# A change to a kernel

A Trainium2 kernel in Tile for eight cores. Each change is traced through the code before it is run; then its result is given, and at the end why.

## The inputs

From the reference program:

~~~python
D_MODEL = 1024
BATCH = 1
SEQ = 2048
DEPTH = 1
D_MIX = D_MODEL
A_HEADS = 4
A_HEAD_DIM = 128
A_WIDTH = A_HEADS * A_HEAD_DIM
SGU_CHUNK = 128
B_HEADS = 4
B_HEAD_V = 128
B_HEAD_K = 64
B_WIDTH_V = B_HEADS * B_HEAD_V
B_WIDTH_K = B_HEADS * B_HEAD_K
GATE_RANK = 16
GATE_TAU = 16.0
GLA_CHUNK = 64
OFF_U = 0
OFF_V = OFF_U + A_WIDTH
OFF_Q = OFF_V + A_WIDTH
OFF_K = OFF_Q + B_WIDTH_K
OFF_BV = OFF_K + B_WIDTH_K
OFF_G = OFF_BV + B_WIDTH_V
OFF_LR = OFF_G + B_WIDTH_V
D_IN = OFF_LR + GATE_RANK
D_FF = 2816
CONV_K = 3
EPS = 1e-6
kernel_name = "hybrid_sgu_gla_convffn_block"
_first_inputs = setup_float32
_narrow_inputs = setup_float32
~~~

The reference program's inputs, by name, type and shape, before any split over the cores:

~~~text
x: bfloat16 [1, 2048, 1024]
norm_mix_pre: bfloat16 [1, 1024]
w_in: bfloat16 [1, 1024, 2576]
sgu_ln_g: bfloat16 [1, 512]
sgu_ln_b: bfloat16 [1, 512]
sgu_w_s: bfloat16 [1, 4, 128, 128]
sgu_b: bfloat16 [1, 4, 128]
gla_w_gk: bfloat16 [1, 16, 256]
gla_b_gk: bfloat16 [1, 256]
gla_norm_g: bfloat16 [1, 128]
w_out: bfloat16 [1, 1024, 1024]
norm_mix_post: bfloat16 [1, 1024]
norm_ffn_pre: bfloat16 [1, 1024]
w_up: bfloat16 [1, 1024, 5632]
conv_w: bfloat16 [1, 3, 5632]
conv_b: bfloat16 [1, 5632]
w_down: bfloat16 [1, 2816, 1024]
norm_ffn_post: bfloat16 [1, 1024]
~~~

## The kernel

This version passes the check below. Parts that the changes do not touch are left out, as marked.

~~~python
import numpy as np
import concourse.bass as bass
import concourse.tile as tile
from concourse import mybir
from concourse.libnrt import (
    TRN2_NUM_CORES_PER_NODE,
    PhysicalAddress,
    get_dma_mask_from_physical,
    logical_to_physical_core_id,
)
BF = mybir.dt.bfloat16
F32 = mybir.dt.float32
I32 = mybir.dt.int32
ALU = mybir.AluOpType
AF = mybir.ActivationFunctionType
AX = mybir.AxisListType
ET = mybir.EngineType
NT = 2
P = 128
D = 1024
KO = 8
DFF = 2816
FT = 22
EPS = 1e-6
NW = 11
BIG = 1e18
NF = 3
def input_shard_spec():
    return {"x": (None, ("core_a", "core_b", "hbm"), None)}
def kernel(tc, ins, outs):
    nc = tc.nc
    PE, V, S, G, SY = nc.tensor, nc.vector, nc.scalar, nc.gpsimd, nc.sync
    groups = [list(range(8))]
    ins = {k: v[tuple([slice(None)] * len(v.shape))] for k, v in ins.items()}
    x_in = ins["x"][0]
    w_in = ins["w_in"][0].rearrange("(ko p) c -> p ko c", p=P)
# ... lines 37 to 48 left out
    with ExitStack() as es:
        cpool = es.enter_context(tc.sbuf_pool(name="const", bufs=1))
        wpool = es.enter_context(tc.sbuf_pool(name="w", bufs=NW))
        kpool = es.enter_context(tc.sbuf_pool(name="keep", bufs=1))
        pspool = es.enter_context(tc.psum_pool(name="ps", bufs=8))
        def ps(dt=F32, shape=(P, 512), nm="ps"):
            return pspool.tile(list(shape), dt, tag="ps", name=nm)
        es.enter_context(tc.manual_schedule(engines=None))
        x = kpool.tile([P, NT, D], BF, name="x")
        r0 = cpool.tile([16, P], BF, name="r0")
        wgk = cpool.tile([17, 256], BF, name="wgk")
        lrw = cpool.tile([P, KO, 16], BF, name="lrw")
        SY.dma_start(out=x[:, 0, :], in_=x_in[0:P, :])
        S.dma_start(out=r0[0:8, :], in_=ins["norm_mix_pre"][0].rearrange("(a b) -> a b", b=P))
        SY.dma_start(out=x[:, 1, :], in_=x_in[P:2 * P, :])
        S.dma_start(out=r0[8:16, :], in_=ins["norm_ffn_pre"][0].rearrange("(a b) -> a b", b=P))
        SY.dma_start(out=lrw[:], in_=w_in[:, :, 2560:2576])
# ... lines 66 to 74 left out
        wt = {}
        def load(i, after=None):
            kind, a = chunks[i]
            tl = wpool.tile([P, 4096], BF, tag="w", name=f"w{i}")
            dm = []
            if kind == "in":
                v = tl[:].rearrange("p (k c) -> p k c", k=8)
                n = 256 if i == 0 else 512
                for c in ((256, 0) if i == 0 else (0,)):
                    dm.append(SY.dma_start(out=v[:, :, c:c + n], in_=w_in[:, :, a + c:a + c + n]))
            elif kind == "out":
                v = tl[:].rearrange("p (k c) -> p k c", k=4)
                dm.append(SY.dma_start(out=v, in_=w_out[:, a:a + 4, :]))
            elif kind == "up":
                v = tl[:].rearrange("p (k h c) -> p k h c", k=8, h=2)
                for h in range(2):
                    dm.append(SY.dma_start(out=v[:, :, h, :],
                                           in_=w_up[:, :, h * DFF + a * 256:h * DFF + (a + 1) * 256]))
            else:
                n = min(4, FT - 4 * a)
                v = tl[:].rearrange("p (k c) -> p k c", k=4)
                dm.append(SY.dma_start(out=v[:, 0:n, :], in_=w_dn[:, 4 * a:4 * a + n, :]))
            wt[i] = v
            if after is not None:
                tc.add_manual_dep(dm[0].ins, after.ins.name,
                                  mybir.DependencyInfo(mybir.DependencyClass.Sync, mybir.DependencyReason.DATA),
                                  reason="the exchange goes ahead of this load")
        load(0)
        SY.dma_start(out=wgk[0:16, :], in_=ins["gla_w_gk"][0])
        SY.dma_start(out=wgk[16:17, :], in_=ins["gla_b_gk"])
        load(1)
        ws = cpool.tile([P, 4, P], BF, name="ws")
        SY.dma_start(out=ws[:], in_=ins["sgu_w_s"][0].rearrange("h t s -> t h s"))
        lng = cpool.tile([P, 512], BF, name="lng")
        SY.dma_start(out=lng[:], in_=ins["sgu_ln_g"].partition_broadcast(P))
        lnb = cpool.tile([P, 512], BF, name="lnb")
        SY.dma_start(out=lnb[:], in_=ins["sgu_ln_b"].partition_broadcast(P))
        load(2)
        pid = SY.partition_id()
        prev_s = cpool.tile([P, 24], F32, name="prev_s")
        SY.dma_start(out=prev_s[:], in_=prev_d[bass.ds(pid, 1), :, :].rearrange("o p f -> (o p) f"))
        load(3)
        bs = cpool.tile([1, 512], BF, name="bs")
        SY.dma_start(out=bs[:], in_=ins["sgu_b"].rearrange("o h t -> o (h t)"))
        gng = cpool.tile([1, P], BF, name="gng")
        SY.dma_start(out=gng[:], in_=ins["gla_norm_g"])
        cw = ins["conv_w"][0].rearrange("i (f c) -> i f c", c=P)
        r1 = cpool.tile([88, P], BF, name="r1")
        SY.dma_start(out=r1[:], in_=ins["conv_w"][0, 0:2, :].rearrange("i (f c) -> (i f) c", c=P))
        r2 = cpool.tile([88, P], BF, name="r2")
        SY.dma_start(out=r2[0:44, :], in_=cw[2])
        SY.dma_start(out=r2[44:88, :], in_=ins["conv_b"][0].rearrange("(f c) -> f c", c=P))
        load(4)
        epsc = cpool.tile([P, 1], F32, name="epsc")
        V.memset(epsc[:], EPS)
        ones_f = cpool.tile([P, P], BF, name="ones_f")
        V.memset(ones_f[:], 1.0)
        onesr = cpool.tile([P, P], F32, name="onesr")
        V.memset(onesr[:], 1.0)
        sp0 = cpool.tile([P, 1], F32, name="sp0")
        S.activation(sp0[:], epsc[:], AF.Softplus)
        ident = cpool.tile([P, P], BF, name="ident")
        G.affine_select(out=ident[:], in_=ones_f[:], pattern=[[-1, P]], compare_op=ALU.is_equal,
                        fill=0.0, base=0, channel_multiplier=1)
        nhalf = cpool.tile([P, 4], F32, name="nhalf")
        G.memset(nhalf[:], -0.5)
        lrT = cpool.tile([17, NT * P], BF, name="lrT")
        G.memset(lrT[:], 1.0)
        tri = cpool.tile([P, P], BF, name="tri")
        G.affine_select(out=tri[:], in_=ones_f[:], pattern=[[1, P]], compare_op=ALU.is_ge,
                        fill=0.0, base=0, channel_multiplier=-1)
        ea = es.enter_context(ExitStack())
        apool = ea.enter_context(tc.sbuf_pool(name="act", bufs=1))
        spool = ea.enter_context(tc.sbuf_pool(name="small", bufs=2))
        attnT = [apool.tile([P, 4, P], BF, name=f"attnT{t}") for t in range(NT)]
        uab = apool.tile([P, 2, 256], BF, name="uab")
        sinb = apool.tile([P, 2, 256], BF, name="sinb")
        rec = kpool.tile([P, 8, 130], I32, name="rec")
        recb = rec[:].bitcast(BF)
        hal = kpool.tile([P, 8, KO], I32, name="hal")
# ... lines 155 to 157 left out
        def keep_warm(n, dst):
            for _ in range(n):
                PE.matmul(dst[:, 0:P], ones_f[:], ones_f[:], start=True, stop=True)
        gcol = cpool.tile([P, 16], F32, name="gcol")
        gpre = gcol[:, 0:8]
        gffn = gcol[:, 8:16]
        hT = apool.tile([P, KO, NT * P], BF, name="hT")
        msx = kpool.tile([P, NT], F32, name="msx")
        xtp = {}
        def x_transpose(t):
            for g, (lo, hi) in enumerate(((0, 5), (5, 8))):
                tp = ps(BF, (P, 1024), f"xT{t}{g}")
                xtp[t, g] = tp[:].rearrange("p (k c) -> p k c", k=8)
                for k in range(lo, hi):
                    PE.transpose(xtp[t, g][:, k, :], x[:, t, k * P:(k + 1) * P], ident[:])
        def x_sq(t):
            junk = spool.tile([P, D], BF, tag="junk", name=f"junk{t}", bufs=1)
            S.activation(junk[:], x[:, t, :], AF.Square, scale=1.0 / 32, accum_out=msx[:, t:t + 1])
# ... lines 176 to 191 left out
        msxe = kpool.tile([P, NT], F32, name="msxe")
        V.tensor_scalar(msxe[:], msx[:], EPS, None, ALU.add)
        msx4 = kpool.tile([P, NT], F32, name="msx4")
        V.tensor_scalar(msx4[:], msxe[:], 4.0, None, ALU.mult)
        rs = kpool.tile([P, NT], F32, name="rs")
        G.tensor_tensor(rs[:], msxe[:], nhalf[:, 0:NT], ALU.pow)
        dg = spool.tile([P, NT, P], F32, name="dg", bufs=1)
        for t in range(NT):
            V.tensor_scalar(dg[:, t, :], ident[:], rs[:, t:t + 1], None, ALU.mult)
        rsh = kpool.tile([P, NT], F32, name="rsh")
# ... lines 202 to 213 left out
        def qk(dst, m, off):
            for k in range(KO):
                PE.matmul(dst[:, m * 256:(m + 1) * 256], wqk[:, k, off + m * P:off + (m + 1) * P], hT[:, k, :],
                          start=k == 0, stop=k == KO - 1)
# ... lines 218 to 221 left out
        rsb = apool.tile([P, 256], F32, name="rsb")
# ... lines 223 to 229 left out
        gk = apool.tile([P, NT, 256], BF, name="gk")
        S.activation(gk[:].rearrange("p t f -> p (t f)"), pg[:], AF.Softplus, scale=-1.0)
        S.activation(sp0[:], gk[:, 0, 0:1], AF.Exp, scale=-1.0)
        kT = apool.tile([P, 4, P], BF, name="kT")
# ... lines 234 to 242 left out
        bT = apool.tile([P, 4, P], F32, name="bT")
        V.tensor_copy(bT[:].rearrange("p a i -> p (a i)"), pb[:])
        nb = apool.tile([P, 6], F32, name="nb")
# ... lines 246 to 248 left out
        ed = apool.tile([P, 6, P], BF, name="ed")
# ... lines 250 to 252 left out
        pd = apool.tile([P, 4], F32, name="pd")
        pay = apool.tile([P, 130], I32, name="pay")
# ... lines 255 to 258 left out
        qT = apool.tile([P, 4, P], BF, name="qT")
        V.scalar_tensor_tensor(qT[:].rearrange("p (m t) i -> p m (t i)", m=2),
                               pq[:].rearrange("p (m n) -> p m n", m=2), 0.125, rsb2, ALU.mult, ALU.mult)
        kdT = apool.tile([P, 6, P], BF, name="kdT")
# ... lines 263 to 266 left out
        for b in range(4):
            n = 32 * (b + 1)
            dk = spool.tile([P, 4, n], F32, tag=f"dk{b}", name=f"dk{b}", bufs=1)
            G.tensor_tensor(dk[:], bT[:, :, 0:n], cen[:, :, b, 15:16].to_broadcast([P, 4, n]), ALU.subtract)
            dks.append(dk)
        vb = apool.tile([P, NT, 512], BF, name="vb")
        pkd = ps(BF, (P, 1024), "pkd")
        kd = apool.tile([P, 6, P], BF, name="kd")
        def vb_mm(t):
            pv = ps(nm=f"pv{t}")
            for k in range(KO):
                PE.matmul(pv[:], hT[:, k, t * P:(t + 1) * P], wt[1][:, k, :], start=k == 0, stop=k == KO - 1)
            S.activation(vb[:, t, :], pv[:], AF.Copy, scale=rs[:, t:t + 1])
# ... lines 280 to 284 left out
        dq = apool.tile([P, 4, P], F32, name="dq")
# ... lines 286 to 288 left out
        eb = apool.tile([P, 4, P], BF, name="eb")
# ... lines 290 to 294 left out
        va = apool.tile([P, NT, 512], BF, name="va")
        pva = [None, None]
        def va_mm(t, lo, hi):
            if lo == 0:
                pva[t] = ps(nm=f"pva{t}")
            for k in range(lo, hi):
                PE.matmul(pva[t][:], hT[:, k, t * P:(t + 1) * P], wt[2][:, k, :], start=k == 0, stop=k == KO - 1)
        qi = apool.tile([P, 4, P], BF, name="qi")
        V.tensor_tensor(qi[:], qT[:], eb[:], ALU.mult)
        qg = apool.tile([P, 2, P], BF, name="qg")
        for m in range(2):
            G.tensor_scalar(qg[:, m, :], qi[:, 2 * m + 1, :], pd[:, 2 * m:2 * m + 1], None, ALU.mult)
        qc = apool.tile([P, 4, P], BF, name="qc")
        V.scalar_tensor_tensor(qc[:], dq[:], BIG, qT[:], ALU.min, ALU.mult)
        kc = [apool.tile([P, 4, 32 * (b + 1)], BF, name=f"kc{b}") for b in range(4)]
        def kc_op(b):
            V.scalar_tensor_tensor(kc[b][:], dks[b][:], BIG, kT[:, :, 0:32 * (b + 1)], ALU.min, ALU.mult)
# ... lines 312 to 322 left out
        def head_of(t_, s):
            return t_[s * 64:(s + 1) * 64, :].rearrange("p (m s v) -> p m s v", m=2, s=2)[:, :, s, :]
# ... lines 325 to 329 left out
        load(5, after=sent1)
        load(6)
        load(7)
        gpost = cpool.tile([P, D], BF, name="gpost")
        SY.dma_start(out=gpost[:], in_=ins["norm_mix_post"].partition_broadcast(P))
        gfpost = cpool.tile([P, D], BF, name="gfpost")
        SY.dma_start(out=gfpost[:], in_=ins["norm_ffn_post"].partition_broadcast(P))
        for i in range(8, NW):
            load(i)
        S.activation(dks[3][:], dks[3][:], AF.Exp, scale=1.0 / 16)
        for s in range(2):
            S.activation(uab[s * 64:(s + 1) * 64, :, s * P:(s + 1) * P], head_of(pU, s), AF.Copy)
        S.activation(sp0[:], dks[3][:, 0, 0:1], AF.Gelu)
        for b in range(4):
            kc_op(b)
        cwT = cpool.tile([P, 2, 88], F32, name="cwT")
        pc = ps(BF, (P, 1024), "pc")
        for i, r in enumerate((r1, r2)):
            PE.transpose(pc[:, i * 88:(i + 1) * 88], r[:], ident[0:88, 0:88])
        PE.transpose(pc[:, 176:177], gng[:], ident[0:1, 0:1])
        V.tensor_copy(cwT[:].rearrange("p a f -> p (a f)"), pc[:, 0:176])
        gngc = cpool.tile([P, 1], F32, name="gngc")
        V.tensor_copy(gngc[:], pc[:, 176:177])
        pws = ps(BF, (P, 1024), "pws")
        wsT = cpool.tile([P, 4, P], BF, name="wsT")
        for h in range(4):
            PE.transpose(pws[:, h * P:(h + 1) * P], ws[:, h, :], ident[:])
        V.tensor_tensor(wsT[:], pws[:, 0:512].rearrange("p (h t) -> p h t", h=4),
                        tri[:].unsqueeze(1).to_broadcast([P, 4, P]), ALU.mult)
        vgs, vst = {}, {}
        def va_gelu(t):
            vgs[t] = spool.tile([P, 512], F32, tag="vg", name=f"vg{t}", bufs=3)
            vs = vst[t] = spool.tile([P, 4], F32, tag="vs", name=f"vs{t}")
            S.activation(vgs[t][:], pva[t][:], AF.Gelu, scale=rs[:, t:t + 1], accum_out=vs[:, 0:1])
            V.tensor_scalar(vs[:, 1:2], vs[:, 0:1], -1.0 / 512, None, ALU.mult)
            vj = spool.tile([P, 512], BF, tag="vj", name=f"vj{t}", bufs=1)
            S.activation(vj[:], vgs[t][:], AF.Square, bias=vs[:, 1:2], accum_out=vs[:, 2:3])
        def va_norm(t):
            vs = vst[t]
            V.tensor_scalar(vs[:, 2:3], vs[:, 2:3], 1.0 / 512, EPS, ALU.mult, ALU.add)
            G.tensor_tensor(vs[:, 3:4], vs[:, 2:3], nhalf[:, 0:1], ALU.pow)
        vos = {}
        def va_out(t):
            vs = vst[t]
            vn = spool.tile([P, 512], BF, tag="vn", name=f"vn{t}", bufs=2)
            V.tensor_scalar(vn[:], vgs[t][:], vs[:, 1:2], vs[:, 3:4], ALU.add, ALU.mult)
            vo = vos[t] = spool.tile([P, 512], BF, tag="vo", name=f"vo{t}", bufs=2)
            V.tensor_tensor(vo[:], vn[:], lng[:], ALU.mult)
        def va_add(t):
            V.tensor_tensor(va[:, t, :], vos[t][:], lnb[:], ALU.add)
        uT = apool.tile([P, NT, 4, P], BF, name="uT")
        pus, us = {}, {}
        def u_mm(t):
            pus[t] = ps(nm=f"puT{t}")
            for m in range(4):
                for k in range(KO):
                    PE.matmul(pus[t][:, m * P:(m + 1) * P], wt[3][:, k, m * P:(m + 1) * P],
                              hT[:, k, t * P:(t + 1) * P], start=k == 0, stop=k == KO - 1)
        def u_gelu(t):
            us[t] = spool.tile([P, 4, P], F32, tag="vg", name=f"us{t}", bufs=3)
            V.tensor_tensor(us[t][:], pus[t][:].rearrange("p (m i) -> p m i", m=4),
                            rsb[:, t * P:(t + 1) * P].unsqueeze(1).to_broadcast([P, 4, P]), ALU.mult)
            S.activation(uT[:, t, :, :], us[t][:], AF.Gelu)
        pavs = {}
        def attn_mm(t):
            pavs[t] = [ps(nm=f"pa{t}{s}")[:, 0:256].rearrange("p (m i) -> p m i", m=2) for s in range(2)]
            for b in range(4):
                n = 32 * (b + 1)
                for m in range(2):
                    for s in range(2):
                        pr = slice(s * 64, (s + 1) * 64)
                        PE.matmul(pavs[t][s][0:n, m, 32 * b:32 * b + 32], kc[b][pr, 2 * m + t, :],
                                  qc[pr, 2 * m + t, 32 * b:32 * b + 32], start=True, stop=True)
        def attn_mask(t, pieces=range(8)):
            av = attnT[t][:].rearrange("p (m s) i -> p m s i", s=2)
            for b, s in ((i // 2, i % 2) for i in pieces):
                    n = 32 * (b + 1)
                    V.tensor_tensor(av[0:n, :, s, 32 * b:32 * b + 32], pavs[t][s][0:n, :, 32 * b:32 * b + 32],
                                    tri[0:n, 32 * b:32 * b + 32].unsqueeze(1).to_broadcast([n, 2, 32]), ALU.mult)
        sg = apool.tile([P, NT, 512], BF, name="sg")
        pgos, ths = {}, {}
        def g_mm(t, lo, hi):
            if lo == 0:
                pgos[t] = ps(nm=f"pgo{t}")
            for k in range(lo, hi):
                PE.matmul(pgos[t][:], hT[:, k, t * P:(t + 1) * P], wt[4][:, k, :], start=k == 0, stop=k == KO - 1)
        def g_tanh(t):
            ths[t] = spool.tile([P, 512], F32, tag="vg", name=f"th{t}", bufs=3)
            S.activation(ths[t][:], pgos[t][:], AF.Tanh, scale=rsh[:, t:t + 1])
        def g_gate(t):
            V.scalar_tensor_tensor(sg[:, t, :], ths[t][:], 1.0, pgos[t][:], ALU.add, ALU.mult)
        oT = apool.tile([P, KO, NT * P], BF, name="oT")
        pzs, pos, orr, obs = {}, {}, {}, {}
        def z_mm(t):
            pz = pzs[t] = ps(nm=f"pz{t}")
            PE.matmul(pz[:], ones_f[0:1, :], bs[0:1, :], start=True, stop=False)
            for h in range(4):
                PE.matmul(pz[:, h * P:(h + 1) * P], va[:, t, h * P:(h + 1) * P], wsT[:, h, :], start=False, stop=h == 3)
        def z_out(t):
            V.tensor_tensor(oT[:, 0:4, t * P:(t + 1) * P], pzs[t][:].rearrange("p (h i) -> p h i", h=4),
                            uT[:, t, :, :], ALU.mult)
        def po_mm(t):
            po = pos[t] = ps(nm=f"po{t}")
            for h in range(4):
                PE.matmul(po[:, h * P:(h + 1) * P], attnT[t][:, h, :], vb[:, t, h * P:(h + 1) * P],
                          start=h == 0, stop=False)
            for m in range(2):
                dst = po[:, m * 256:(m + 1) * 256]
                if t == 1:
                    PE.matmul(dst, qi[:, 2 * m + 1, :], uab[:, m, :], start=False, stop=False)
                    PE.matmul(dst, qg[:, m, :], sinb[:, m, :], start=False, stop=m == 1)
                else:
                    PE.matmul(dst, qi[:, 2 * m, :], sinb[:, m, :], start=False, stop=m == 1)
        def po_norm(t):
            oss = spool.tile([P, 4], F32, tag="oss", name=f"oss{t}")
            for h in range(4):
                osq = spool.tile([P, P], BF, tag="osq", name=f"osq{t}{h}")
                S.activation(osq[:], pos[t][:, h * P:(h + 1) * P], AF.Square, scale=128 ** -0.5, accum_out=oss[:, h:h + 1])
            oa = spool.tile([P, 4], F32, tag="oa", name=f"oa{t}")
            orr[t] = spool.tile([P, 4], F32, tag="orr", name=f"orr{t}")
            V.tensor_scalar(oa[:], oss[:], EPS, msx4[:, t:t + 1], ALU.add, ALU.mult)
            G.tensor_tensor(orr[t][:], oa[:], nhalf[:], ALU.pow)
        def gla_ob(t):
            o1 = spool.tile([P, 512], BF, tag="o1", name=f"o1{t}")
            for h in range(4):
                S.activation(o1[:, h * P:(h + 1) * P], pos[t][:, h * P:(h + 1) * P], AF.Copy, scale=orr[t][:, h:h + 1])
            ob = obs[t] = spool.tile([P, 512], BF, tag="ob", name=f"ob{t}", bufs=2)
            V.tensor_tensor(ob[:], o1[:], sg[:, t, :], ALU.mult)
        pots = {}
        def pot_alloc(t):
            pots[t] = ps(BF, (P, 1024), f"pot{t}")
        def gla_tail(t):
            for h in range(4):
                PE.transpose(pots[t][:, h * P:(h + 1) * P], obs[t][:, h * P:(h + 1) * P], ident[:])
            for q in range(2):
                S.activation(oT[:, 4 + 2 * q:6 + 2 * q, t * P:(t + 1) * P],
                             pots[t][:, q * 256:(q + 1) * 256].rearrange("p (h i) -> p h i", h=2), AF.Copy, scale=gngc[:])
        x1 = kpool.tile([P, NT, D], F32, name="x1")
        m2 = kpool.tile([P, NT, D], BF, name="m2")
        h2T = kpool.tile([P, KO, 2 + NT * P], BF, name="h2T")
        pm = {0: [None, None], 1: [None, None]}
        def out_mm(t, half, n):
            if half == 0:
                pm[t][n] = ps(nm=f"pm{t}{n}")
            for k in range(4):
                PE.matmul(pm[t][n][:], oT[:, 4 * half + k, t * P:(t + 1) * P], wt[5 + half][:, k, n * 512:(n + 1) * 512],
                          start=half == 0 and k == 0, stop=half == 1 and k == 3)
        mn = [kpool.tile([P, 16], F32, name=f"mn{t}") for t in range(NT)]
        dgs = [[kpool.tile([P, P], BF, name=f"dg{t}{i}") for i in range(2)] for t in range(NT)]
        def mix_sq(t, n):
            jj = spool.tile([P, 512], BF, tag="jj", name=f"j{t}{n}", bufs=1)
            S.activation(jj[:], pm[t][n][:], AF.Square, scale=1.0 / 32, accum_out=mn[t][:, n:n + 1])
        def mix_r(t):
            a = mn[t]
            V.scalar_tensor_tensor(a[:, 2:3], a[:, 0:1], EPS, a[:, 1:2], ALU.add, ALU.add)
            G.tensor_tensor(a[:, 3:4], a[:, 2:3], nhalf[:, 0:1], ALU.pow)
        def mix_m2(t, n):
            c = slice(n * 512, (n + 1) * 512)
            V.tensor_tensor(m2[:, t, c], pm[t][n][:], gpost[:, c], ALU.mult)
            jj = spool.tile([P, 512], BF, tag="jd", name=f"jd{t}{n}", bufs=1)
            S.activation(jj[:], m2[:, t, c], AF.Square, scale=1.0 / 32, accum_out=mn[t][:, 5 + 2 * n:6 + 2 * n])
        def mix_c(t, n):
            c = slice(n * 512, (n + 1) * 512)
            jj = spool.tile([P, 512], BF, tag="jc", name=f"jc{t}{n}", bufs=1)
            V.scalar_tensor_tensor(jj[:], m2[:, t, c], 2.0 / D, x[:, t, c], ALU.mult, ALU.mult,
                                   accum_out=mn[t][:, 4 + 2 * n:5 + 2 * n])
        def mix_diag(t):
            a = mn[t]
            r = a[:, 3:4]
            V.tensor_tensor(a[:, 8:10], a[:, 4:6], a[:, 6:8], ALU.add)
            V.tensor_scalar(a[:, 10:11], a[:, 9:10], r, a[:, 8:9], ALU.mult, ALU.add)
            V.tensor_scalar(a[:, 11:12], a[:, 10:11], r, msxe[:, t:t + 1], ALU.mult, ALU.add)
            V.tensor_scalar(a[:, 13:14], a[:, 11:12], EPS, None, ALU.max)
            G.tensor_tensor(a[:, 12:13], a[:, 13:14], nhalf[:, 0:1], ALU.pow)
            V.tensor_scalar(dgs[t][0][:], ident[:], a[:, 12:13], None, ALU.mult)
            V.tensor_scalar(dgs[t][1][:], ident[:], a[:, 12:13], r, ALU.mult, ALU.mult)
        h2ps = {}
        def h2_mm(t):
            for g in range(2):
                tp = h2ps[t, g] = ps(nm=f"h2T{t}{g}")
                for k in range(4 * g, 4 * g + 4):
                    d = tp[:, (k % 4) * P:(k % 4 + 1) * P]
                    PE.matmul(d, x[:, t, k * P:(k + 1) * P], dgs[t][0][:], start=True, stop=False)
                    PE.matmul(d, m2[:, t, k * P:(k + 1) * P], dgs[t][1][:], start=False, stop=True)
        def h2_out(t):
            for k in range(4):
                S.activation(h2T[:, k, 2 + t * P:2 + (t + 1) * P], h2ps[t, 0][:, k * P:(k + 1) * P], AF.Copy,
                             scale=gcol[:, 8 + k:9 + k])
            V.tensor_tensor(h2T[:, 4:8, 2 + t * P:2 + (t + 1) * P], h2ps[t, 1][:].rearrange("p (k c) -> p k c", k=4),
                            gffn[:, 4:8].unsqueeze(2).to_broadcast([P, 4, P]), ALU.mult)
        va_gelu(1)
        va_mm(0, 0, 8)
# ... lines 522 to 525 left out
        decm = spool.tile([P, 2, 8], F32, name="decm")
        pvb = prev_s[:, 0:8].unsqueeze(1).to_broadcast([P, 2, 8])
        recd = rec[:].bitcast(F32)[:, :, 128:130]
        V.tensor_tensor(decm[:], recd.rearrange("p r m -> p m r"), pvb, ALU.mult)
        attn_mask(0, (0,))
        V.tensor_tensor(decm[:], decm[:], prev_s[:, 8:16].unsqueeze(1).to_broadcast([P, 2, 8]), ALU.add)
        suf = spool.tile([P, 2, 8], F32, name="suf")
        V.memset(suf[:, :, 7:8], 1.0)
        for m in range(2):
            V.tensor_tensor_scan(suf[:, m, 0:7][:, ::-1], decm[:, m, 1:8][:, ::-1], onesr[:, 0:7], 1.0, ALU.mult, ALU.mult)
        va_norm(1)
        swm = spool.tile([P, 2, 8], F32, name="swm")
        V.tensor_tensor(swm[:], suf[:], pvb, ALU.mult)
        sp_ = apool.tile([P, 7, P], F32, name="sp_")
        G.tensor_tensor(sp_[:], recb[:, 0:7, P:2 * P], swm[:, 1, 0:7].unsqueeze(2).to_broadcast([P, 7, P]), ALU.mult)
        G.tensor_tensor(sp_[:, 0:3, :], sp_[:, 0:3, :], sp_[:, 3:6, :], ALU.add)
        G.tensor_tensor(sp_[:, 0, :], sp_[:, 0, :], sp_[:, 6, :], ALU.add)
        G.tensor_tensor(sp_[:, 0, :], sp_[:, 0, :], sp_[:, 1, :], ALU.add)
        for s in range(2):
            pr = slice(s * 64, (s + 1) * 64)
            G.tensor_tensor(sinb[pr, 1, s * P:(s + 1) * P], sp_[pr, 0, :], sp_[pr, 2, :], ALU.add)
        sin = apool.tile([P, P], F32, name="sin")
        attn_mask(0, (1,))
        V.tensor_scalar(sin[:], recb[:, 0, 0:P], swm[:, 0, 0:1], None, ALU.mult)
        attn_mask(0, (2,))
        for r in range(1, 6):
            V.scalar_tensor_tensor(sin[:], recb[:, r, 0:P], swm[:, 0, r:r + 1], sin[:], ALU.mult, ALU.add)
            attn_mask(0, (r + 2,))
        for s in range(2):
            pr = slice(s * 64, (s + 1) * 64)
            V.scalar_tensor_tensor(sinb[pr, 0, s * P:(s + 1) * P], recb[pr, 6, 0:P], swm[pr, 0, 6:7], sin[pr, :],
                                   ALU.mult, ALU.add)
        u_mm(1)
        u_gelu(1)
        g_mm(1, 0, 8)
        g_tanh(1)
        po_mm(1)
        po_norm(1)
        va_out(1)
        va_add(1)
        va_norm(0)
        g_gate(1)
        u_mm(0)
        z_mm(1)
        z_out(1)
        u_gelu(0)
        gla_ob(1)
        va_out(0)
        va_add(0)
        po_mm(0)
        po_norm(0)
        g_mm(0, 0, 8)
        g_tanh(0)
        g_gate(0)
        out_mm(1, 0, 0)
        pot_alloc(1)
        gla_tail(1)
        out_mm(1, 0, 1)
        z_mm(0)
        z_out(0)
        gla_ob(0)
        out_mm(1, 1, 0)
        mix_sq(1, 0)
        mix_m2(1, 0)
        mix_c(1, 0)
        out_mm(1, 1, 1)
        mix_sq(1, 1)
        mix_r(1)
        mix_m2(1, 1)
        mix_c(1, 1)
        out_mm(0, 0, 0)
        pot_alloc(0)
        gla_tail(0)
        out_mm(0, 0, 1)
        mix_diag(1)
        out_mm(0, 1, 0)
        mix_sq(0, 0)
        mix_m2(0, 0)
        h2_mm(1)
        h2_out(1)
        out_mm(0, 1, 1)
        hp = kpool.tile([P, KO], I32, name="hp")
        V.tensor_copy(hp[:].bitcast(BF).rearrange("p (k c) -> p k c", k=KO), h2T[:, :, 2 * P:2 * P + 2])
        cc.remote_dma_broadcast_einops(hal[:], hp[:], remote_sem=hsem, repeat="R p f -> S p R f")
        sent2 = cc.last_trigger
        cc.wait_inc(hsem, 16, acquire=[hal[:]])
        ccx.close()
        load(NW, after=sent2)
        for i in range(NW + 1, NW + 7):
            load(i)
        mix_sq(0, 1)
        mix_r(0)
        mix_m2(0, 1)
        mix_c(0, 0)
        mix_c(0, 1)
        mix_diag(0)
        NN = NT * P
        pps = {}
        def up(f, lo, hi, first, last):
            c, o = 7 + f // 2, (f % 2) * P
            for h in range(2):
                if (f, h) not in pps:
                    pps[f, h] = ps(nm=f"up{f}_{h}")
                for k in range(KO):
                    PE.matmul(pps[f, h][:, lo:hi], wt[c][:, k, h, o:o + P], h2T[:, k, lo:hi],
                              start=first and k == 0, stop=last and k == KO - 1)
        for f in range(NF):
            up(f, 2 + P, 2 + NN, True, False)
        h2_mm(0)
        h2_out(0)
        S.activation(sp0[:], msxe[:, 0:1], AF.Gelu_apprx_tanh)
        halb = hal[:].bitcast(BF)
        ht = kpool.tile([P, 16, 8], F32, name="ht")
        V.tensor_tensor(ht[:], halb.rearrange("p r c -> p c r"), prev_s[:, 16:24].unsqueeze(1).to_broadcast([P, 16, 8]),
                        ALU.mult)
        hr = kpool.tile([P, 16], F32, name="hr")
        V.tensor_reduce(hr[:], ht[:], AX.X, ALU.add)
        V.tensor_copy(h2T[:, :, 0:2], hr[:].rearrange("p (k c) -> p k c", c=2))
        for t in (1, 0):
            G.tensor_scalar(x1[:, t, :], m2[:, t, :], mn[t][:, 3:4], None, ALU.mult)
            G.tensor_tensor(x1[:, t, :], x1[:, t, :], x[:, t, :], ALU.add)
        ea.close()
        apool = es.enter_context(tc.sbuf_pool(name="ffn", bufs=1, reuse_waits="tile"))
        spool = es.enter_context(tc.sbuf_pool(name="small2", bufs=3, reuse_waits="tile"))
        aT = apool.tile([P, FT, NN], BF, name="aT")
        fin = [apool.tile([P, 7, D], BF, name=f"fin{t}") for t in range(NT)]
        ge_in = {}
        def gate(f):
            res = ge_in.pop(f)
            ge = spool.tile([P, NN], BF, tag="ge", name=f"ge{f}", bufs=3)
            S.activation(ge[:], res[0][:], AF.Gelu_apprx_tanh)
            V.tensor_tensor(aT[:, f, :], ge[:], res[1][:], ALU.mult)
        for f in range(FT):
            res = []
            up(f, 0, 2 + (P if f < NF else NN), f >= NF, True)
            for h in range(2):
                col = h * FT + f
                pp = pps[f, h]
                y0 = spool.tile([P, NN], F32, tag="y0", name=f"y0_{f}_{h}", bufs=4)
                S.activation(y0[:], pp[:, 2:NN + 2], AF.Identity, bias=cwT[:, 1, 44 + col:45 + col],
                             scale=cwT[:, 1, col:col + 1])
                y1 = spool.tile([P, NN], F32, tag="y1", name=f"y1_{f}_{h}", bufs=4)
                V.scalar_tensor_tensor(y1[:], pp[:, 1:NN + 1], cwT[:, 0, 44 + col:45 + col], y0[:], ALU.mult, ALU.add)
                y2 = spool.tile([P, NN], BF, tag="y2", name=f"y2_{f}_{h}", bufs=6)
                V.scalar_tensor_tensor(y2[:], pp[:, 0:NN], cwT[:, 0, col:col + 1], y1[:], ALU.mult, ALU.add)
                res.append(y2)
            ge_in[f] = res
# ... lines 673 to 676 left out
        gate(FT - 1)
        cc = ccx.enter_context(tc.collective(replica_groups=groups, shared_outs=[f_[:] for f_ in fin], sems=8))
        outv = out.rearrange("(r t p) d -> t p r d", t=NT, p=P)
        arrivals = [[(0, list(range(1, 8)))], [(r, [r]) for r in (1, 3, 5, 4, 7, 2, 6)]]
        def gather_rank0(t, src):
            for arm in tc.SwitchCoreId([ET.Pool, ET.SP], n=2 * TRN2_NUM_CORES_PER_NODE):
                node = arm.node_id_4 & 1
                rank = arm.logical % 8
                base = arm.logical - rank
                def phys(r):
                    return logical_to_physical_core_id(base + r, node, trn_type="TRN2")
                dst = phys(0)
                if rank == 0:
                    SY.dma_start(out=outv[t][:, 0, :], in_=src[:])
                    cc.wait_entry_barrier(synchronizes=[fin[t][:]])
                    for sem, rs_ in arrivals[t]:
                        n = sum(bin(get_dma_mask_from_physical(phys(r), dst)).count("1") for r in rs_)
                        part = fin[t][:, rs_[0] - 1:rs_[-1], :]
                        cc.wait_inc(cc.sems[sem], n, acquire=[part])
                        SY.dma_start(out=outv[t][:, rs_[0]:rs_[-1] + 1, :], in_=part)
                else:
                    pa = PhysicalAddress.from_phys(dst)
                    cc.remote_dma(fin[t][:, rank - 1, :], src[:], remote_sem=cc.sems[[s for s, rs_ in arrivals[t] if rank in rs_][0]], pid=pa.pnc, routing_id=pa.rid,
                                  dma_engine_mask=get_dma_mask_from_physical(phys(rank), dst))
        def ffn_norm(t, pmt, ot):
            a = spool.tile([P, 4], F32, tag="na", name=f"fa{t}")
            m2 = spool.tile([P, D], F32, tag="m2", name=f"fm2{t}", bufs=2)
            for n in range(2):
                jj = spool.tile([P, 512], BF, tag="jj", name=f"fj{t}{n}", bufs=1)
                S.activation(jj[:], pmt[n][:], AF.Square, scale=1.0 / 32, accum_out=a[:, n:n + 1])
                if n == 1:
                    V.scalar_tensor_tensor(a[:, 2:3], a[:, 0:1], EPS, a[:, 1:2], ALU.add, ALU.add)
                    G.tensor_tensor(a[:, 3:4], a[:, 2:3], nhalf[:, 0:1], ALU.pow)
                V.tensor_tensor(m2[:, n * 512:(n + 1) * 512], pmt[n][:], gfpost[:, n * 512:(n + 1) * 512], ALU.mult)
            rr = a[:, 3:4]
            for c, e in ((slice(0, 512), V), (slice(512, 1024), V)):
                e.scalar_tensor_tensor(ot[:, c], m2[:, c], rr, x1[:, t, c], ALU.mult, ALU.add)
        for t in range(NT):
            pd_ = [ps(nm=f"pdn{t}{n}") for n in range(2)]
            for n in range(2):
                for f in range(FT):
                    PE.matmul(pd_[n][:], aT[:, f, t * P:(t + 1) * P], wt[18 + f // 4][:, f % 4, n * 512:(n + 1) * 512],
                              start=f == 0, stop=f == FT - 1)
            ot = apool.tile([P, D], BF, name=f"ot{t}")
            ffn_norm(t, pd_, ot)
            gather_rank0(t, ot)
        ccx.close()
~~~

## The check

Each version is built for the chip and then run in the instruction-level simulator with its race detector on. The run must end, and the outputs must be finite and agree with the reference within bounds. A version can fail by a data race, a semaphore race, a deadlock, NaN or inf, wrong values, a read of memory that it has not written, or a refusal by the build. The simulator fills memory that was never written with NaN and refuses most reads of bytes that still belong to an earlier tile. Tile gives a tile its slot at its first write; tiles of one tag take their slots in the order in which the code first writes them, while other ready work may be reordered; a deadlock over slots is found when the kernel is built.

## Change 1, to the kernel above

~~~diff
--- before.py
+++ after.py
@@ -25,6 +25,7 @@
 NW = 11
 BIG = 1e18
 NF = 3
+CS = ((0, 512), (512, 768), (768, 1024))
 def input_shard_spec():
     return {"x": (None, ("core_a", "core_b", "hbm"), None)}
 def kernel(tc, ins, outs):
@@ -359,14 +360,15 @@
         vgs, vst = {}, {}
         def va_gelu(t):
             vgs[t] = spool.tile([P, 512], F32, tag="vg", name=f"vg{t}", bufs=3)
-            vs = vst[t] = spool.tile([P, 4], F32, tag="vs", name=f"vs{t}")
+            vs = vst[t] = spool.tile([P, 5], F32, tag="vs", name=f"vs{t}")
             S.activation(vgs[t][:], pva[t][:], AF.Gelu, scale=rs[:, t:t + 1], accum_out=vs[:, 0:1])
+            V.tensor_scalar(vs[:, 4:5], vs[:, 0:1], -512 ** -1.5, None, ALU.mult)
             V.tensor_scalar(vs[:, 1:2], vs[:, 0:1], -1.0 / 512, None, ALU.mult)
             vj = spool.tile([P, 512], BF, tag="vj", name=f"vj{t}", bufs=1)
-            S.activation(vj[:], vgs[t][:], AF.Square, bias=vs[:, 1:2], accum_out=vs[:, 2:3])
+            S.activation(vj[:], vgs[t][:], AF.Square, bias=vs[:, 4:5], scale=512 ** -0.5, accum_out=vs[:, 2:3])
         def va_norm(t):
             vs = vst[t]
-            V.tensor_scalar(vs[:, 2:3], vs[:, 2:3], 1.0 / 512, EPS, ALU.mult, ALU.add)
+            V.tensor_scalar(vs[:, 2:3], vs[:, 2:3], EPS, None, ALU.add)
             G.tensor_tensor(vs[:, 3:4], vs[:, 2:3], nhalf[:, 0:1], ALU.pow)
         vos = {}
         def va_out(t):
@@ -467,42 +469,51 @@
         x1 = kpool.tile([P, NT, D], F32, name="x1")
         m2 = kpool.tile([P, NT, D], BF, name="m2")
         h2T = kpool.tile([P, KO, 2 + NT * P], BF, name="h2T")
-        pm = {0: [None, None], 1: [None, None]}
+        pm = {0: [None] * 3, 1: [None] * 3}
         def out_mm(t, half, n):
+            lo, hi = CS[n]
             if half == 0:
-                pm[t][n] = ps(nm=f"pm{t}{n}")
+                pm[t][n] = ps(nm=f"pm{t}{n}")[:, 0:hi - lo]
             for k in range(4):
-                PE.matmul(pm[t][n][:], oT[:, 4 * half + k, t * P:(t + 1) * P], wt[5 + half][:, k, n * 512:(n + 1) * 512],
+                PE.matmul(pm[t][n], oT[:, 4 * half + k, t * P:(t + 1) * P], wt[5 + half][:, k, lo:hi],
                           start=half == 0 and k == 0, stop=half == 1 and k == 3)
         mn = [kpool.tile([P, 16], F32, name=f"mn{t}") for t in range(NT)]
         dgs = [[kpool.tile([P, P], BF, name=f"dg{t}{i}") for i in range(2)] for t in range(NT)]
         def mix_sq(t, n):
-            jj = spool.tile([P, 512], BF, tag="jj", name=f"j{t}{n}", bufs=1)
-            S.activation(jj[:], pm[t][n][:], AF.Square, scale=1.0 / 32, accum_out=mn[t][:, n:n + 1])
+            lo, hi = CS[n]
+            jj = spool.tile([P, hi - lo], BF, tag=f"jj{min(n, 1)}", name=f"j{t}{n}", bufs=1)
+            S.activation(jj[:], pm[t][n], AF.Square, scale=1.0 / 32, accum_out=mn[t][:, n:n + 1])
         def mix_r(t):
             a = mn[t]
-            V.scalar_tensor_tensor(a[:, 2:3], a[:, 0:1], EPS, a[:, 1:2], ALU.add, ALU.add)
-            G.tensor_tensor(a[:, 3:4], a[:, 2:3], nhalf[:, 0:1], ALU.pow)
+            V.scalar_tensor_tensor(a[:, 3:4], a[:, 0:1], EPS, a[:, 1:2], ALU.add, ALU.add)
+            V.tensor_tensor(a[:, 15:16], a[:, 2:3], a[:, 3:4], ALU.add)
+            G.tensor_tensor(a[:, 10:11], a[:, 15:16], nhalf[:, 0:1], ALU.pow)
         def mix_m2(t, n):
-            c = slice(n * 512, (n + 1) * 512)
-            V.tensor_tensor(m2[:, t, c], pm[t][n][:], gpost[:, c], ALU.mult)
-            jj = spool.tile([P, 512], BF, tag="jd", name=f"jd{t}{n}", bufs=1)
-            S.activation(jj[:], m2[:, t, c], AF.Square, scale=1.0 / 32, accum_out=mn[t][:, 5 + 2 * n:6 + 2 * n])
+            lo, hi = CS[n]
+            V.tensor_tensor(m2[:, t, lo:hi], pm[t][n], gpost[:, lo:hi], ALU.mult)
+        def mix_d(t, n):
+            lo, hi = CS[n]
+            jj = spool.tile([P, hi - lo], BF, tag=f"jd{min(n, 1)}", name=f"jd{t}{n}", bufs=1)
+            S.activation(jj[:], m2[:, t, lo:hi], AF.Square, scale=1.0 / 32, accum_out=mn[t][:, 5 + 2 * n:6 + 2 * n])
         def mix_c(t, n):
-            c = slice(n * 512, (n + 1) * 512)
-            jj = spool.tile([P, 512], BF, tag="jc", name=f"jc{t}{n}", bufs=1)
-            V.scalar_tensor_tensor(jj[:], m2[:, t, c], 2.0 / D, x[:, t, c], ALU.mult, ALU.mult,
+            lo, hi = CS[n]
+            jj = spool.tile([P, hi - lo], BF, tag=f"jc{min(n, 1)}", name=f"jc{t}{n}", bufs=1)
+            V.scalar_tensor_tensor(jj[:], m2[:, t, lo:hi], 2.0 / D, x[:, t, lo:hi], ALU.mult, ALU.mult,
                                    accum_out=mn[t][:, 4 + 2 * n:5 + 2 * n])
+        def mix_r2(t):
+            a = mn[t]
+            V.tensor_tensor(a[:, 11:12], a[:, 10:11], a[:, 10:11], ALU.mult)
         def mix_diag(t):
             a = mn[t]
-            r = a[:, 3:4]
-            V.tensor_tensor(a[:, 8:10], a[:, 4:6], a[:, 6:8], ALU.add)
-            V.tensor_scalar(a[:, 10:11], a[:, 9:10], r, a[:, 8:9], ALU.mult, ALU.add)
-            V.tensor_scalar(a[:, 11:12], a[:, 10:11], r, msxe[:, t:t + 1], ALU.mult, ALU.add)
-            V.tensor_scalar(a[:, 13:14], a[:, 11:12], EPS, None, ALU.max)
-            G.tensor_tensor(a[:, 12:13], a[:, 13:14], nhalf[:, 0:1], ALU.pow)
-            V.tensor_scalar(dgs[t][0][:], ident[:], a[:, 12:13], None, ALU.mult)
-            V.tensor_scalar(dgs[t][1][:], ident[:], a[:, 12:13], r, ALU.mult, ALU.mult)
+            r = a[:, 10:11]
+            jr = spool.tile([P, 3, 2], F32, tag="jr", name=f"jr{t}")
+            V.scalar_tensor_tensor(jr[:], a[:, 4:10].rearrange("p (n c) -> p n c", c=2), 1.0,
+                                   a[:, 10:12].unsqueeze(1).to_broadcast([P, 3, 2]), ALU.mult, ALU.mult,
+                                   accum_out=a[:, 12:13])
+            V.tensor_scalar(a[:, 13:14], a[:, 12:13], msxe[:, t:t + 1], EPS, ALU.add, ALU.max)
+            G.tensor_tensor(a[:, 14:15], a[:, 13:14], nhalf[:, 0:1], ALU.pow)
+            V.tensor_scalar(dgs[t][0][:], ident[:], a[:, 14:15], None, ALU.mult)
+            V.tensor_scalar(dgs[t][1][:], ident[:], a[:, 14:15], r, ALU.mult, ALU.mult)
         h2ps = {}
         def h2_mm(t):
             for g in range(2):
@@ -533,7 +544,6 @@
         V.memset(suf[:, :, 7:8], 1.0)
         for m in range(2):
             V.tensor_tensor_scan(suf[:, m, 0:7][:, ::-1], decm[:, m, 1:8][:, ::-1], onesr[:, 0:7], 1.0, ALU.mult, ALU.mult)
-        va_norm(1)
         swm = spool.tile([P, 2, 8], F32, name="swm")
         V.tensor_tensor(swm[:], suf[:], pvb, ALU.mult)
         sp_ = apool.tile([P, 7, P], F32, name="sp_")
@@ -544,6 +554,8 @@
         for s in range(2):
             pr = slice(s * 64, (s + 1) * 64)
             G.tensor_tensor(sinb[pr, 1, s * P:(s + 1) * P], sp_[pr, 0, :], sp_[pr, 2, :], ALU.add)
+        va_norm(1)
+        va_norm(0)
         sin = apool.tile([P, P], F32, name="sin")
         attn_mask(0, (1,))
         V.tensor_scalar(sin[:], recb[:, 0, 0:P], swm[:, 0, 0:1], None, ALU.mult)
@@ -556,47 +568,56 @@
             V.scalar_tensor_tensor(sinb[pr, 0, s * P:(s + 1) * P], recb[pr, 6, 0:P], swm[pr, 0, 6:7], sin[pr, :],
                                    ALU.mult, ALU.add)
         u_mm(1)
-        u_gelu(1)
         g_mm(1, 0, 8)
         g_tanh(1)
-        po_mm(1)
-        po_norm(1)
+        u_gelu(1)
         va_out(1)
         va_add(1)
-        va_norm(0)
         g_gate(1)
         u_mm(0)
         z_mm(1)
+        po_mm(1)
+        po_norm(1)
+        va_out(0)
+        va_add(0)
         z_out(1)
         u_gelu(0)
+        po_mm(0)
+        g_mm(0, 0, 8)
+        z_mm(0)
         gla_ob(1)
-        va_out(0)
-        va_add(0)
-        po_mm(0)
+        z_out(0)
         po_norm(0)
-        g_mm(0, 0, 8)
+        out_mm(1, 0, 0)
         g_tanh(0)
+        pot_alloc(1)
+        out_mm(1, 0, 1)
+        gla_tail(1)
         g_gate(0)
-        out_mm(1, 0, 0)
-        pot_alloc(1)
-        gla_tail(1)
-        out_mm(1, 0, 1)
-        z_mm(0)
-        z_out(0)
         gla_ob(0)
+        out_mm(1, 0, 2)
         out_mm(1, 1, 0)
         mix_sq(1, 0)
         mix_m2(1, 0)
-        mix_c(1, 0)
         out_mm(1, 1, 1)
         mix_sq(1, 1)
+        out_mm(1, 1, 2)
+        mix_m2(1, 1)
+        pot_alloc(0)
+        mix_sq(1, 2)
+        gla_tail(0)
+        mix_c(1, 0)
         mix_r(1)
-        mix_m2(1, 1)
+        mix_m2(1, 2)
+        mix_d(1, 0)
         mix_c(1, 1)
+        mix_d(1, 1)
+        mix_r2(1)
+        mix_d(1, 2)
+        mix_c(1, 2)
         out_mm(0, 0, 0)
-        pot_alloc(0)
-        gla_tail(0)
         out_mm(0, 0, 1)
+        out_mm(0, 0, 2)
         mix_diag(1)
         out_mm(0, 1, 0)
         mix_sq(0, 0)
@@ -604,6 +625,7 @@
         h2_mm(1)
         h2_out(1)
         out_mm(0, 1, 1)
+        out_mm(0, 1, 2)
         hp = kpool.tile([P, KO], I32, name="hp")
         V.tensor_copy(hp[:].bitcast(BF).rearrange("p (k c) -> p k c", k=KO), h2T[:, :, 2 * P:2 * P + 2])
         cc.remote_dma_broadcast_einops(hal[:], hp[:], remote_sem=hsem, repeat="R p f -> S p R f")
@@ -614,26 +636,30 @@
         for i in range(NW + 1, NW + 7):
             load(i)
         mix_sq(0, 1)
+        mix_m2(0, 1)
+        mix_sq(0, 2)
         mix_r(0)
-        mix_m2(0, 1)
+        mix_m2(0, 2)
+        mix_d(0, 0)
         mix_c(0, 0)
+        mix_d(0, 1)
         mix_c(0, 1)
+        mix_r2(0)
+        mix_d(0, 2)
+        mix_c(0, 2)
         mix_diag(0)
         NN = NT * P
         pps = {}
-        def up(f, lo, hi, first, last):
+        def up(f, lo, hi, first, last, halves=(0, 1)):
             c, o = 7 + f // 2, (f % 2) * P
-            for h in range(2):
+            for h in halves:
                 if (f, h) not in pps:
                     pps[f, h] = ps(nm=f"up{f}_{h}")
                 for k in range(KO):
                     PE.matmul(pps[f, h][:, lo:hi], wt[c][:, k, h, o:o + P], h2T[:, k, lo:hi],
                               start=first and k == 0, stop=last and k == KO - 1)
         for f in range(NF):
-            up(f, 2 + P, 2 + NN, True, False)
-        h2_mm(0)
-        h2_out(0)
-        S.activation(sp0[:], msxe[:, 0:1], AF.Gelu_apprx_tanh)
+            up(f, 2 + P, 2 + NN, True, False, (0, 1) if f < NF - 1 else (0,))
         halb = hal[:].bitcast(BF)
         ht = kpool.tile([P, 16, 8], F32, name="ht")
         V.tensor_tensor(ht[:], halb.rearrange("p r c -> p c r"), prev_s[:, 16:24].unsqueeze(1).to_broadcast([P, 16, 8]),
@@ -641,8 +667,12 @@
         hr = kpool.tile([P, 16], F32, name="hr")
         V.tensor_reduce(hr[:], ht[:], AX.X, ALU.add)
         V.tensor_copy(h2T[:, :, 0:2], hr[:].rearrange("p (k c) -> p k c", c=2))
+        h2_mm(0)
+        up(NF - 1, 2 + P, 2 + NN, True, False, (1,))
+        h2_out(0)
+        S.activation(sp0[:], msxe[:, 0:1], AF.Gelu_apprx_tanh)
         for t in (1, 0):
-            G.tensor_scalar(x1[:, t, :], m2[:, t, :], mn[t][:, 3:4], None, ALU.mult)
+            G.tensor_scalar(x1[:, t, :], m2[:, t, :], mn[t][:, 10:11], None, ALU.mult)
             G.tensor_tensor(x1[:, t, :], x1[:, t, :], x[:, t, :], ALU.add)
         ea.close()
         apool = es.enter_context(tc.sbuf_pool(name="ffn", bufs=1, reuse_waits="tile"))
@@ -677,9 +707,9 @@
         gate(FT - 1)
         cc = ccx.enter_context(tc.collective(replica_groups=groups, shared_outs=[f_[:] for f_ in fin], sems=8))
         outv = out.rearrange("(r t p) d -> t p r d", t=NT, p=P)
-        arrivals = [[(0, list(range(1, 8)))], [(r, [r]) for r in (1, 3, 5, 4, 7, 2, 6)]]
+        arrivals = [[(0, list(range(1, 8)))], [(r, [r]) for r in (1, 5, 4, 3, 2, 7, 6)]]
         def gather_rank0(t, src):
-            for arm in tc.SwitchCoreId([ET.Pool, ET.SP], n=2 * TRN2_NUM_CORES_PER_NODE):
+            for arm in tc.SwitchCoreId([ET.Pool, ET.SP, ET.Activation][:2 + t], n=2 * TRN2_NUM_CORES_PER_NODE):
                 node = arm.node_id_4 & 1
                 rank = arm.logical % 8
                 base = arm.logical - rank
@@ -689,33 +719,34 @@
                 if rank == 0:
                     SY.dma_start(out=outv[t][:, 0, :], in_=src[:])
                     cc.wait_entry_barrier(synchronizes=[fin[t][:]])
-                    for sem, rs_ in arrivals[t]:
+                    for i, (sem, rs_) in enumerate(arrivals[t]):
                         n = sum(bin(get_dma_mask_from_physical(phys(r), dst)).count("1") for r in rs_)
                         part = fin[t][:, rs_[0] - 1:rs_[-1], :]
                         cc.wait_inc(cc.sems[sem], n, acquire=[part])
-                        SY.dma_start(out=outv[t][:, rs_[0]:rs_[-1] + 1, :], in_=part)
+                        e = S if i % 2 else SY
+                        e.dma_start(out=outv[t][:, rs_[0]:rs_[-1] + 1, :], in_=part)
                 else:
                     pa = PhysicalAddress.from_phys(dst)
                     cc.remote_dma(fin[t][:, rank - 1, :], src[:], remote_sem=cc.sems[[s for s, rs_ in arrivals[t] if rank in rs_][0]], pid=pa.pnc, routing_id=pa.rid,
                                   dma_engine_mask=get_dma_mask_from_physical(phys(rank), dst))
         def ffn_norm(t, pmt, ot):
-            a = spool.tile([P, 4], F32, tag="na", name=f"fa{t}")
-            m2 = spool.tile([P, D], F32, tag="m2", name=f"fm2{t}", bufs=2)
-            for n in range(2):
-                jj = spool.tile([P, 512], BF, tag="jj", name=f"fj{t}{n}", bufs=1)
-                S.activation(jj[:], pmt[n][:], AF.Square, scale=1.0 / 32, accum_out=a[:, n:n + 1])
+            a = spool.tile([P, 8], F32, tag="na", name=f"fa{t}")
+            fm = spool.tile([P, D], F32, tag="m2", name=f"fm{t}", bufs=2)
+            for n, (lo, hi) in enumerate(CS):
+                jj = spool.tile([P, hi - lo], BF, tag="jj", name=f"fj{t}{n}", bufs=1)
+                S.activation(jj[:], pmt[n], AF.Square, scale=1.0 / 32, accum_out=a[:, n:n + 1])
                 if n == 1:
-                    V.scalar_tensor_tensor(a[:, 2:3], a[:, 0:1], EPS, a[:, 1:2], ALU.add, ALU.add)
-                    G.tensor_tensor(a[:, 3:4], a[:, 2:3], nhalf[:, 0:1], ALU.pow)
-                V.tensor_tensor(m2[:, n * 512:(n + 1) * 512], pmt[n][:], gfpost[:, n * 512:(n + 1) * 512], ALU.mult)
-            rr = a[:, 3:4]
-            for c, e in ((slice(0, 512), V), (slice(512, 1024), V)):
-                e.scalar_tensor_tensor(ot[:, c], m2[:, c], rr, x1[:, t, c], ALU.mult, ALU.add)
+                    V.scalar_tensor_tensor(a[:, 3:4], a[:, 0:1], EPS, a[:, 1:2], ALU.add, ALU.add)
+                V.tensor_tensor(fm[:, lo:hi], pmt[n], gfpost[:, lo:hi], ALU.mult)
+            V.tensor_tensor(a[:, 5:6], a[:, 2:3], a[:, 3:4], ALU.add)
+            G.tensor_tensor(a[:, 4:5], a[:, 5:6], nhalf[:, 0:1], ALU.pow)
+            for c in (slice(0, 512), slice(512, 1024)):
+                V.scalar_tensor_tensor(ot[:, c], fm[:, c], a[:, 4:5], x1[:, t, c], ALU.mult, ALU.add)
         for t in range(NT):
-            pd_ = [ps(nm=f"pdn{t}{n}") for n in range(2)]
-            for n in range(2):
+            pd_ = [ps(nm=f"pdn{t}{n}")[:, 0:hi - lo] for n, (lo, hi) in enumerate(CS)]
+            for n, (lo, hi) in enumerate(CS):
                 for f in range(FT):
-                    PE.matmul(pd_[n][:], aT[:, f, t * P:(t + 1) * P], wt[18 + f // 4][:, f % 4, n * 512:(n + 1) * 512],
+                    PE.matmul(pd_[n], aT[:, f, t * P:(t + 1) * P], wt[18 + f // 4][:, f % 4, lo:hi],
                               start=f == 0, stop=f == FT - 1)
             ot = apool.tile([P, D], BF, name=f"ot{t}")
             ffn_norm(t, pd_, ot)
~~~

### Trace

1. The diff, hunk by hunk.
   - `CS` splits 1024 columns into 512, 256 and 256.
   - `va_gelu`/`va_norm`: `vs` grows to 5 columns, and the 1/512 moves into the Square.
   - `out_mm` and the `mix_*` helpers: three PSUM pieces per t, new `mn` columns, tags `jj0/jj1`, `jd0/jd1`, `jc0/jc1`, `jr`.
   - `va_norm(1)` and `va_norm(0)` move behind the `sinb` adds.
   - The main sequence is reordered: `ps` banks, tag `vg`, `oT`, `sg`.
   - `up` gains `halves`; the halo copy moves ahead of `h2_mm(0)`; `x1` reads `mn` column 10.
   - The gather gets a new arrival order and Activation issues some stores.
   - `ffn_norm` and the down matmuls use `CS`.

2. `vs`. Does the variance survive? `-512 ** -1.5` is -(512^-1.5). The Square takes vg·512^-0.5 - sum·512^-1.5, which is (vg - mean)/sqrt(512), so its sum is the variance. `va_norm` adds only EPS. Column 1 still holds -mean for `va_out`, and column 4 is written before the Square reads it. The values agree.

3. `mn` columns.
   - `mix_sq` writes 0, 1, 2.
   - `mix_r` forms 3 = a0 + EPS + a1, 15 = a2 + a3 and 10 = a15^-0.5.
   - `mix_c` writes 4, 6, 8; `mix_d` writes 5, 7, 9; `mix_r2` writes 11 = r².
   - The `jr` operation views 4:10 as three (c, d) pairs against (r, r²), so column 12 = r·Σc + r²·Σd.
   - The old code formed (Σd·r + Σc)·r + msxe, the same value once column 13 adds `msxe`.

   Before `mix_diag(1)` stand `mix_c` and `mix_d` for n = 0, 1, 2, and likewise for t = 0. Both operands of the `jr` operation are SBUF F32. `x1` reads column 10, which is r. No column is read before its writer.

4. Matmul pieces. `pm[t][n]` covers 512, 256 and 256 columns, each in its own bank. `wt[5+half][:, k, lo:hi]` lies inside 1024 columns. `start` falls on half 0, k 0. By the Trainium skill's page on PSUM, that flag clears bits only in its own bank and written quadrants, so interleaving the three groups costs no partial sum.

5. Do eight `ps` slots suffice in the new order? Taking each release where its last reader stands:
   - `u_mm(1)`, `g_mm(1)`: 2 held, freed by `u_gelu(1)` and `g_gate(1)`.
   - `u_mm(0)`, `z_mm(1)`, `po_mm(1)`: 3 held; `z_out(1)` and `u_gelu(0)` free two.
   - `po_mm(0)`, `g_mm(0)`, `z_mm(0)`: 4 held with po1; `gla_ob(1)` and `z_out(0)` free two.
   - pm10, pm11, pot1 beside po0 and pgo0: 5 held.
   - pm12 follows the release of pot1, po0 and pgo0: 3 held.
   - `out_mm(0,0,*)`: 3, then two for `h2_mm(1)` after `mix_m2(0,0)`: 4 held.
   - Five `up` tiles, two for `h2_mm(0)`, and `up` f=2, h=1: exactly 8.

   The next new tile belongs to f=3, after `h2_out(0)` and the convolutions of f=0 to 2. pot1 is written after pm11 although its `tile()` call is earlier; the first write decides.

6. Tag `vg`, `bufs=3`. The code writes vg1, then vg0 (that call is in the left-out lines; `va_norm(0)` needs it), then th1, then us1. Can us1 get a slot? vg1 is freed by `va_out(1)`, vg0 by `va_out(0)`, th1 by `g_gate(1)`, and all three stand after `u_gelu(1)` on Vector. Formerly us1 was third and freed its slot through the Gelu on Scalar. If Vector were held to text order, its write of us1 would wait for its own later `va_out(1)`, a cycle.

7. Following that cycle. The stated rule fixes the order only of first writes within one tag; other ready work may move. `va_out(1)` writes vn1 and vo1, of other tags with two slots each, and reads vg1 and `vs` columns 1 and 3, all from `va_norm(1)` or earlier. Nothing in it needs us1. It can go ahead, release vg1 and let us1 in. Later us0 and th0 find slots from vg0, th1 and us1. What `manual_schedule(engines=None)` holds fixed is not printed, so this closes by the stated rule but stays the weakest place.

8. Reordered data. `z_mm(0)` follows `va_add(0)`; `z_out(0)` follows `u_gelu(0)`; `gla_ob(1)` follows `po_norm(1)` and `g_gate(1)`; `gla_ob(0)` follows `g_gate(0)`. `out_mm(1,1,0)` follows `gla_tail(1)`, and `gla_tail(0)` precedes `out_mm(0,1,0)`. Each reader of `oT` has its writer ahead.

9. Halo and `up`. The first five groups and the late one read `h2T` columns 130 to 257, written by `h2_out(1)`. The halo writes columns 0:2 and `h2_out(0)` writes 2:130, both before the FFN loop reads 0:130. Group f=2, h=1 still starts before the loop's `start=False` matmuls; the cleared bits over columns 0:130 make those overwrite first. The halo wait needs only the eight cores' `hp`, made from t=1, so no ring of cores forms.

10. Gather. t=0 has one arrival, i=0, so only Sync stores and the two-engine switch suffices. For t=1, i = 1, 3, 5 use Scalar, and `[:2 + t]` then includes Activation. Each rank r has its own `cc.sems[r]`, and slot 0 serves t=0, so the new order mixes no counts. `acquire=[part]` precedes each store; source and destination ranges match.

11. `ffn_norm`. Column 3 = a0 + EPS + a1 at n=1, column 5 adds a2 after the loop, and column 4 is the power. Three banks per t make six for both. Tag `jj` takes its largest shape, 512. `fm` is fully written over 0:1024 before `ot`. The early pool grows by about 1.5 KiB; with lines left out, a total cannot be formed.

12. Weighing. Arithmetic, columns, banks and semaphores hold. The riskiest new access is the us1 write, fourth in a three-slot tag; `va_out(1)`, ready and free to move ahead, closes it. A schedule strict in text order would turn it into a build deadlock, the only rival forecast. The forecast is a pass, with modest confidence.

Verdict before the run: it passes the check (chance of passing: 57 in 100).

### Result

The version deadlocked.

~~~text
concourse.bass_interp.DeadlockException: Deadlock detected!
Tile us1_633 (needed by I-634, InstTensorTensor from kernel.py::392) is waiting for a slot of tag 'vg' of pool 'small' (bufs=3); all of that tag's slots are held by th1_631, vg0_545, vg1_485.
If the tiles on a line above must be live at the same time, raise bufs= for their tag or give some of them another tag.
Core 0, ins I-635, InstActivation from kernel.py::394 deadlocked waiting for instruction I-634, InstTensorTensor from kernel.py::392 to complete in instruction I-635
Core 0, ins I-637, InstTensorScalarPtr from kernel.py::377 deadlocked waiting for instruction I-634, InstTensorTensor from kernel.py::392 to start in instruction I-637
Core 0, ins I-639, InstTensorTensor from kernel.py::379 deadlocked waiting for instruction I-637, InstTensorScalarPtr from kernel.py::377 to complete in instruction I-639
Core 0, ins I-640, InstTensorTensor from kernel.py::381 deadlocked waiting for instruction I-639, InstTensorTensor from kernel.py::379 to complete in instruction I-640
Core 0, ins I-641, InstTensorScalarPtr from kernel.py::422 deadlocked waiting for instruction I-640, InstTensorTensor from kernel.py::381 to start in instruction I-641
Core 0, ins I-677, InstMatmult from kernel.py::429 deadlocked waiting for instruction I-640, InstTensorTensor from kernel.py::381 to complete in instruction I-677
Core 0, ins I-678, InstMatmult from kernel.py::429 deadlocked waiting for instruction I-640, InstTensorTensor from kernel.py::381 to complete in instruction I-678
Core 0, ins I-678, InstMatmult from kernel.py::429 deadlocked waiting for instruction I-677, InstMatmult from kernel.py::429 to start in instruction I-678
Core 0, ins I-679, InstMatmult from kernel.py::429 deadlocked wai
~~~

## Trying a fix

Step 6 of the trace found this fault: us1 (I-634, line 392) needs a `vg` slot, th1, vg0 and vg1 hold all three, and `va_out(1)` (I-637, line 377), vg1's last reader, waits behind it on Vector. It has to come first.

~~~diff
--- before.py
+++ after.py
@@ -571,6 +571,6 @@
         g_mm(1, 0, 8)
         g_tanh(1)
+        va_out(1)
         u_gelu(1)
-        va_out(1)
         va_add(1)
         g_gate(1)
~~~

In text order `va_out(1)` now releases vg1 before us1 is written. `va_out(0)` and `g_gate(1)` release vg0 and th1 before us0, and th0 comes later still, so `bufs=3` suffices with no added space. `va_out(1)` needs nothing from us1, and PSUM stays within eight banks. The risk left is a second fault hidden behind this early deadlock, in the rewritten mix part, the halo order or the gather with Activation stores, and unseen lines. Chance of passing: 82 in 100.

The patched version passed the check.

The pass confirms that `va_out(1)` ahead of `u_gelu(1)` breaks the cycle; it was not run on a chip. "It has to come first" is too strict. With three slots, `g_gate(1)`, the last reader of th1, placed ahead of `u_gelu(1)` would free a slot as well, and so would `u_gelu(1)` placed back ahead of `g_tanh(1)`. `bufs=4` would also give us1 a slot, for 2 KiB more per partition. None of these was run. The move keeps `g_tanh(1)` ahead of `u_gelu(1)` and cures the fault. It gives up the Vector multiply of `u_gelu(1)` running ahead of `va_out(1)`. No other printed place needs mending.

## Why change 1 failed

The rule that decides comes from the message together with the code: under `manual_schedule(engines=None)` the Vector instructions here are not moved past one another, and a slot is freed only after the tile's last reader. The wait of I-637 for I-634 to "start", two Vector instructions with no data and no tag of first writes between them, is that text order.

Before the change `u_gelu(1)` stood ahead of `g_tanh(1)`. `us1` took the third slot and its reader, the Gelu on Scalar, freed it for `th1` without any later Vector work.

On a chip. The build stops while the instructions are being ordered, so no program exists and nothing reaches a chip.

The trace in hindsight. Step 7 went wrong. It dismissed the cycle of step 6 with "It can go ahead, release vg1 and let us1 in", assuming that `va_out(1)` may overtake the write of `us1` on its own engine. It has no data need of `us1`, but the kernel opens `es.enter_context(tc.manual_schedule(engines=None))`, and step 7 named that line and then decided without it. Step 12 repeats the error where it calls `va_out(1)` "ready and free to move ahead". The hand-interleaved calls, such as `attn_mask(0, (r + 2,))` between the `sin` operations, also point to a text order that is kept.

Steps 5, 8 and 9 hold: the patched version keeps their `ps` order, their reader-after-writer order and their halo order, and it passed.

To carry over. When calls are reordered under `manual_schedule`, write the first writes of each shared tag in text order, and check that the slot each one needs is freed by an instruction that stands before it on the same engine, or by another engine that does not wait on it.
